# A change to a kernel

A Trainium2 kernel in Tile for eight cores. Each change is traced through the code before it is run; then its result is given, and at the end why.

## The inputs

From the reference program:

~~~python
D_MODEL = 1024
BATCH = 1
SEQ = 512
DEPTH = 1
PLE_DIM = 256
ATTN_WIDTH = D_MODEL // 2
CONV_WIDTH = D_MODEL - ATTN_WIDTH
ATTN_HEAD_DIM = 64
N_ATTN_HEADS = ATTN_WIDTH // (2 * ATTN_HEAD_DIM)
ATTN_V_DIM = 2 * ATTN_HEAD_DIM
QK_COLS = N_ATTN_HEADS * 2 * ATTN_HEAD_DIM
V_COLS = N_ATTN_HEADS * ATTN_V_DIM
IN_COLS = 2 * QK_COLS + V_COLS + 2 * CONV_WIDTH
CONV_KERNEL = 31
ROPE_THETA = 10000.0
Q_BLOCK = 128
N_PEER_HEADS = 8
N_KEYS = 128
N_EXPERTS = N_KEYS * N_KEYS
PEER_TOPK = 16
PEER_QUERY_DIM = 256
PEER_HALF = PEER_QUERY_DIM // 2
PEER_CHUNK = 128
EPS = 1e-6
kernel_name = "hymba_conv_diffattn_peer_ple"
_drawn_inputs = setup_float32
def setup_float32(seed: int = 0) -> dict:
    key = jax.random.key(0)
    ks = jax.random.split(key, 24)
    f32 = jnp.float32
    nrm = lambda k, shape, s: jax.random.normal(k, shape, f32) * s
    gain = lambda k, shape: 1.0 + 0.02 * jax.random.normal(k, shape, f32)
    L, D = DEPTH, D_MODEL
    return {
        "x": nrm(ks[0], (BATCH, SEQ, D), 1.0),
        "p": nrm(ks[1], (DEPTH, BATCH, SEQ, PLE_DIM), 1.0),
        "attn_norm_g": gain(ks[2], (L, D)),
        "w_in": nrm(ks[3], (L, D, IN_COLS), D ** -0.5),
        "lambda_q1": nrm(ks[4], (L, ATTN_HEAD_DIM), 0.1),
        "lambda_k1": nrm(ks[5], (L, ATTN_HEAD_DIM), 0.1),
        "lambda_q2": nrm(ks[6], (L, ATTN_HEAD_DIM), 0.1),
        "lambda_k2": nrm(ks[7], (L, ATTN_HEAD_DIM), 0.1),
        "subln_g": gain(ks[8], (L, ATTN_V_DIM)),
        "conv_w": nrm(ks[9], (L, CONV_KERNEL, CONV_WIDTH), CONV_KERNEL ** -0.5),
        "conv_b": nrm(ks[10], (L, CONV_WIDTH), 0.02),
        "conv_ln_g": gain(ks[11], (L, CONV_WIDTH)),
        "conv_ln_b": nrm(ks[12], (L, CONV_WIDTH), 0.02),
        "w_out": nrm(ks[13], (L, D, D), D ** -0.5),
        "ffn_norm_g": gain(ks[14], (L, D)),
        "peer_wq": nrm(ks[15], (L, D, N_PEER_HEADS * PEER_QUERY_DIM), D ** -0.5),
        "peer_keys": nrm(ks[16], (L, 2, N_KEYS, PEER_HALF), PEER_HALF ** -0.5),
        "peer_u": nrm(ks[17], (L, N_EXPERTS, D), D ** -0.5),
        "peer_v": nrm(ks[18], (L, N_EXPERTS, D), N_PEER_HEADS ** -0.5),
        "ple_norm_g": gain(ks[19], (L, D)),
        "ple_w_gate": nrm(ks[20], (L, D, D), D ** -0.5),
        "ple_w_proj": nrm(ks[21], (L, PLE_DIM, D), PLE_DIM ** -0.5),
        "final_norm_g": gain(ks[22], (D,)),
    }
def setup_float32(seed=0):
    import zlib
    import numpy as np
    out = dict(_drawn_inputs(seed))
    spreads = {}
    factors = {'subln_g': 8.811,
     'conv_ln_g': 10.033,
     'conv_ln_b': 19.228,
     'ffn_norm_g': 7.935,
     'ple_norm_g': 200.0,
     'final_norm_g': 22.378}
    for name, (base, spread) in spreads.items():
        noise = np.random.default_rng([zlib.crc32(name.encode()), seed]).standard_normal(out[name].shape)
        drawn = base * np.exp(spread * noise) if base else spread * noise
        out[name] = __import__('jax').numpy.asarray(drawn.astype(out[name].dtype))
    for name, factor in factors.items():
        out[name] = (out[name] * factor).astype(out[name].dtype)
    return out
def setup_inputs():
    return {k: jnp.asarray(v).astype(jnp.bfloat16) for k, v in setup_float32(0).items()}
~~~

## The kernel

This version passes the check below. Parts that the changes do not touch are left out, as marked.

~~~python
import numpy as np
import ml_dtypes
import concourse.bass as bass
from concourse import mybir
AL = mybir.AluOpType
# ... lines 6 to 11 stand in the diff
EIGHT = ("core_a", "core_b", "hbm")
EPS = 1e-6
BIG = 1.0e30
def input_shard_spec():
    return {
        "conv_w": (None, None, EIGHT),
        "conv_b": (None, EIGHT),
        "peer_wq": (None, None, EIGHT),
        "peer_u": (None, EIGHT, None),
        "peer_v": (None, EIGHT, None),
    }
def _tables():
    bf = ml_dtypes.bfloat16
    d, half = 64, 32
# ... lines 26 to 33 stand in the diff
    sel = np.zeros((128, 2, 32), np.float32)
    for j in range(2):
# ... lines 36 to 50 stand in the diff
            for j in range(nj):
                codes.append(i * 16 + j)
    cu = np.concatenate([np.arange(128), np.array(codes)]).astype(np.uint32)
    cu = np.tile(cu[None], (128, 1))
    sc = np.zeros((2, 128, 3), np.float32)
# ... lines 56 to 71 stand in the diff
    def after(ins_, other):
        tc.add_manual_dep(ins_.ins, other.ins.name,
                          mybir.DependencyInfo(mybir.DependencyClass.Sync, mybir.DependencyReason.DATA),
                          reason="hold a bulk load back")
    queue = []
    def bulk(out, in_, hold=None):
        d = Y.dma_start(out=out, in_=in_)
        if hold is not None:
            after(d, hold)
        elif len(queue) >= 3:
            after(d, queue[-3])
        queue.append(d)
    def exch(dst, src, pattern, gather=False, **sizes):
        with tc.collective(replica_groups=RG, shared_outs=[dst], sems=1) as cc:
            kw = dict(repeat=pattern) if gather else dict(rearrange=pattern)
            inc = cc.remote_dma_broadcast_einops(dst, src, remote_sem=cc.sems[0], sizes=sizes or None, **kw)
            cc.wait_inc(cc.sems[0], inc, acquire=[dst])
    with tc.sbuf_pool(name="const", bufs=1) as cp, \
# ... lines 90 to 92 left out
        def pmm(name="mm", shape=(128, 512), dt=F32):
            return ps.tile(list(shape), dt, name=name, tag="mm", bufs=3)
        def ptp(shape, dt=BF):
            return ps.tile(list(shape), dt, name="tp", tag="tp", bufs=1)
        def put(shape, dt=BF):
            return ps.tile(list(shape), dt, name="ut", tag="ut", bufs=2)
        def psm(shape, dt=F32, name="sm"):
            return ps.tile(list(shape), dt, name=name, tag="acc", bufs=2)
        UT = bp.tile([128, 8, 2048], BF, name="UT")
        wo = bp.tile([128, 8, 1024], BF, name="wo", tag="wog")
        wq = bp.tile([128, 8, 256], BF, name="wq")
        kyT = cp.tile([128, 2, 128], BF, name="kyT")
        h1 = bp.tile([128, 2, 256], F32, name="h1")
        oT = bp.tile([128, 8, 32], BF, name="oT")
        yR = bp.tile([64, 8, 2, 32], BF, name="yR")
        mTs = [bp.tile([128, 4, 64], BF, name="mTs%d" % c) for c in range(2)]
# ... lines 109 to 128 stand in the diff
        lamv = cp.tile([128, 4, 64], BF, name="lamv")
        slg = cp.tile([128, 128], BF, name="slg")
        fing = cp.tile([128, 256], BF, name="fing")
        lam = cp.tile([128, 2], F32, name="lam")
        nlam = cp.tile([128, 1], F32, name="nlam")
# ... lines 134 to 139 stand in the diff
        V.memset(ones[:], 1.0)
        V.memset(onesb[:], 1.0)
        def pw(ms, nm):
            rs = cp.tile(list(ms.shape), F32, name="rs" + nm)
            P.tensor_tensor(rs[:], ms, mhalf[: ms.shape[0], : ms.shape[1]], AL.pow)
            return rs
        def rstd_from(ss, scale, nm):
            ms = cp.tile([ss.shape[0], ss.shape[1]], F32, name="ms" + nm)
            V.tensor_scalar(ms[:], ss, scale, EPS, AL.mult, AL.add)
            return pw(ms[:], nm)
        uv = ins["peer_u"][0].rearrange("(a p) f -> p a f", p=128)
        ur = [None] * 16
        def load_u(a, hold=None):
            ur[a] = bp.tile([128, 1024], BF, name="uv%d" % a, tag="uv", bufs=16)
            bulk(ur[a][:], uv[:, a], hold)
        ucount = [0]
        def ugrp(n, eng, deep=False):
            for _ in range(n):
                a = ucount[0]
                ucount[0] += 1
                pu = pmm("ut2", (128, 8, 128), BF) if deep and a % 2 else put([128, 8, 128])
                for k in range(8):
                    T.transpose(pu[:, k], ur[a][:, k * 128:(k + 1) * 128], ident)
                dst = UT[:, :, a * 128:(a + 1) * 128]
                if eng == "S" or (eng == "B" and a % 2):
                    S.copy(dst, pu[:])
                else:
                    V.tensor_copy(dst, pu[:])
# ... lines 168 to 234 stand in the diff
            mx = pa.tile([128, 4], F32, name="mx")
            zz = pa.tile([128, 4], F32, name="zz")
# ... lines 237 to 252 stand in the diff
                        pts[b // 2, hk] = put([128, 4, 256]) if b < 2 else pmm("pt", (128, 4, 256), BF)
                    for k in range(4):
                        kk = hk * 4 + k
                        T.transpose(pts[b // 2, hk][:, k, (b % 2) * 128:(b % 2) * 128 + 128], xs[:, b, kk * 128:(kk + 1) * 128], ident)
            def evac_x(hb, k):
                for hk in range(2):
                    kk = hk * 4 + k
                    dst, src = aT[:, kk, hb * 256:hb * 256 + 256], pts[hb, hk][:, k]
                    if hk:
# ... lines 262 to 375 stand in the diff
                dgp = pa.tile([128, 2, 128], BF, name="dgp", bufs=2)
                for c in range(2):
# ... lines 378 to 406 stand in the diff
            pst = psm([64, 2])
# ... lines 408 to 444 stand in the diff
            V.tensor_tensor(yn[:], yn[:], pbc[:, 1:2, :].to_broadcast([128, 4, 64]), AL.subtract)
            yz = pa.tile([128, 4, 64], F32, name="yz")
            V.tensor_tensor(yz[:], yn[:], lnT[:, 0:4, None].to_broadcast([128, 4, 64]), AL.mult)
            V.tensor_tensor(yz[:], yz[:], lnT[:, 4:8, None].to_broadcast([128, 4, 64]), AL.add)
            S.activation(yt[:], yz[:], AF.Tanh)
            yc = pa.tile([128, 4, 64], BF, name="yc")
            V.scalar_tensor_tensor(yc[:], yt[:], 1.0, yz[:], AL.add, AL.mult)
# ... lines 452 to 485 stand in the diff
                src = pht[c][:].rearrange("p b (q t) -> p q b t", q=4)
                dst = mTs[c][:].rearrange("p q (b t) -> p q b t", b=2)
                if c:
                    S.copy(dst, src)
                else:
                    V.tensor_copy(dst, src)
            with tc.collective(replica_groups=RG, shared_outs=[t[:] for t in mT], sems=4) as cc:
                incs = [cc.remote_dma_broadcast_einops(mT[i][:], mTs[i // 2][:, i % 2 * 2:i % 2 * 2 + 2], remote_sem=cc.sems[i], repeat="R p q t -> S p R q t") for i in range(4)]
                for i in range(4):
                    cc.wait_inc(cc.sems[i], incs[i], acquire=[mT[i][:]])
            pk = ptp([128, 256])
            for c in range(2):
                T.transpose(pk[:, c * 128:(c + 1) * 128], kyr[:, c], ident)
            V.tensor_copy(kyT[:].rearrange("p c n -> p (c n)"), pk[:])
            ugrp(4, "B", deep=True)
        with tc.sbuf_pool(name="pb", bufs=1, reuse_waits="tile") as pb:
# ... lines 502 to 509 left out
            pqs = [pmm("pq"), pmm("pq")]
            for mq in range(4):
                for c in range(2):
                    for i in range(mq * 2, mq * 2 + 2):
                        _, q, k = ks[i]
                        m_ = T.matmul(pqs[c][:].rearrange("p (j r i) -> p j r i", j=4, r=8), wq[:, k, c * 128:(c + 1) * 128], mvc[mq // 2][q], start=i == 0, stop=i == 7)
                        first = first or m_
            for c in range(2):
                for hb in range(2):
# ... lines 519 to 625 left out
            def onehots(ix, u):
# ... lines 627 to 630 left out
                V.tensor_tensor(oh2[:], iotE[:], ix[:, 1:2, ts_].to_broadcast([128, 128, 16]), AL.is_equal)
                V.tensor_tensor(oh2[:], oh2[:], ix[:, 2:3, ts_].to_broadcast([128, 128, 16]), AL.mult)
                return oh1, oh2
            def g_mm(Gs, u, oh, part):
                oh1, oh2 = oh
                for t0 in range(part * 8, part * 8 + 8, 4):
                    pg = put([128, 4, 128], F32)
                    for t in range(4):
                        T.matmul(pg[:, t], oh2[:, :, t0 + t], oh1[:, :, t0 + t], start=True, stop=True)
                    S.copy(Gs[:, :, u * 16 + t0:u * 16 + t0 + 4].rearrange("p e t -> p t e"), pg[:])
            Gr = []
            def send_g(Gs):
                g = pb.tile([128, 8, 16, 32], BF, name="Gr", bufs=2)
                exch(g[:].rearrange("p r e t -> p r (e t)"), Gs[:].rearrange("p (s e) t -> p s (e t)", s=8), "R p S f -> S p R f")
                Gr.append(g)
            topk_a(0)
            a_tile(0)
            ugrp(1, "S")
            a_tile(1)
            ugrp(1, "S")
            topk_b(0)
            a_tile(2)
            ugrp(1, "S")
            topk_a(1)
            a_tile(3)
            ugrp(1, "S")
            val0 = topk_c(0)
            topk_b(1)
            a_tile(4)
            ugrp(1, "S")
            a_tile(5)
            ix0 = send_ix(val0)
            ugrp(1, "S")
# ... lines 664 to 670 stand in the diff
            a_tile(9)
            ix1 = send_ix(val1)
            Gs0 = pb.tile([128, 128, 32], BF, name="Gs", bufs=1)
            g_mm(Gs0, 0, oa, 0)
            a_tile(10)
# ... lines 676 to 683 left out
            ppt = ptp([128, 2, 64])
            for k in range(2):
                T.transpose(ppt[:, k], po[:, k * 128:(k + 1) * 128], ident[0:64, 0:64])
            pT2 = pb.tile([128, 2, 64], BF, name="pT2")
            S.copy(pT2[:], ppt[:])
# ... lines 689 to 694 left out
            pe_ = pmm("pe_", (128, 2, 256))
            for b in range(2):
                for k in range(2):
                    for dq in range(4):
                        T.matmul(pe_[dq * 32:dq * 32 + 32, b], pT2[:, k, b * 32:b * 32 + 32], wp[:, k, dq * 256:dq * 256 + 256],
                                 start=k == 0, stop=k == 1, tile_position=(0, dq * 32))
# ... lines 701 to 739 left out
            def reduce_y(j):
# ... lines 741 to 743 left out
                for dq in range(4):
                    src = yrr[j][dq // 2][:, dq % 2 * 256:dq % 2 * 256 + 256] if j == 3 else yrr[j][:, dq * 256:dq * 256 + 256]
# ... lines 746 to 793 left out
            def fin4(b):
# ... lines 795 to 803 left out
                with tc.collective(replica_groups=RG, shared_outs=[ogs[0][:], ogs[1][:]], sems=2) as cc:
                    incs = [cc.remote_dma_broadcast_einops(ogs[c][:], ofs[c][:], remote_sem=cc.sems[c], repeat="R p d -> S p R d") for c in range(2)]
# ... lines 806 to 846 left out
~~~

## The check

Each version is built for the chip and then run in the instruction-level simulator with its race detector on. The run must end, and the outputs must be finite and agree with the reference within bounds. A version can fail by a data race, a semaphore race, a deadlock, NaN or inf, wrong values, a read of memory that it has not written, or a refusal by the build. The simulator fills memory that was never written with NaN and refuses most reads of bytes that still belong to an earlier tile. Tile gives a tile its slot at its first write; tiles of one tag take their slots in the order in which the code first writes them, while other ready work may be reordered; a deadlock over slots is found when the kernel is built.

## Change 1, to the kernel above

~~~diff
--- before.py
+++ after.py
@@ -6,6 +6,7 @@
 AF = mybir.ActivationFunctionType
 BF = mybir.dt.bfloat16
 F32 = mybir.dt.float32
+F16 = mybir.dt.float16
 U32 = mybir.dt.uint32
 AX = mybir.AxisListType
 RG = [list(range(8))]
@@ -26,8 +27,8 @@
     inv = 1.0 / (10000.0 ** (np.arange(half, dtype=np.float32) * 2.0 / d))
     ang = np.arange(512, dtype=np.float32)[None, :] * inv[:, None].astype(np.float32)
     cos, sin = np.cos(ang), np.sin(ang)
-    cs = np.stack([np.tile(cos, (4, 1)), np.concatenate([-sin, sin, -sin, sin])], axis=1)
-    cs = cs.astype(np.float32)
+    tab = 16.0 * np.concatenate([cos, sin, -sin, np.ones((1, 512), np.float32)]).T
+    tab = tab.reshape(4, 128, 97).transpose(1, 0, 2).astype(np.float16)
     perm = np.zeros((128, 128), np.float32)
     for i in range(128):
         perm[i ^ 32, i] = 1.0
@@ -36,15 +37,14 @@
         for p in range(128):
             sel[p, j, j * 16 + p % 16] = 1.0
     ident = np.eye(128, dtype=np.float32)
-    id2 = np.concatenate([np.eye(64), np.eye(64)], axis=0)
     iot = np.tile(np.arange(128, dtype=np.float32)[None], (128, 1))
     ir = np.tile(np.repeat(np.arange(16, dtype=np.float32), 16)[None], (128, 1))
-    tri = np.where(np.arange(128)[None] <= np.arange(128)[:, None], 0.0, BIG)
+    tri = np.where(np.arange(128)[None] <= np.arange(128)[:, None], 0.0, -BIG)
     pair = np.zeros((128, 128), np.float32)
     for a in range(128):
         for b in range(128):
             pair[a, b] = 1.0 if a % 32 == b % 32 else 0.0
-    cb = np.concatenate([ident, perm, sel.reshape(128, 64), id2, iot, ir, tri, pair], axis=1).astype(bf)
+    cb = np.concatenate([ident, perm, tri, sel.reshape(128, 64), iot, ir, pair], axis=1).astype(bf)
     codes = []
     for i0, ni, nj in CAND:
         for i in range(i0, i0 + ni):
@@ -56,16 +56,16 @@
     for s in range(2):
         sc[s, :, 0] = s
         sc[s, :, 1] = 1 - s
-        sc[s, :, 2] = 0.0 if s else BIG
-    return cs, cb, cu, sc
+        sc[s, :, 2] = 0.0 if s else -BIG
+    return tab, cb, cu, sc
 CAND = [(0, 1, 16), (1, 1, 8), (2, 2, 5), (4, 4, 3), (8, 8, 1)]
 NC = sum(a * b for _, a, b in CAND)
 def kernel(tc, ins, outs):
     nc = tc.nc
     V, S, P, T, Y = nc.vector, nc.scalar, nc.gpsimd, nc.tensor, nc.sync
     ET = mybir.EngineType
-    cs_n, cb_n, cu_n, sc_n = _tables()
-    cs_d = nc.inline_tensor(cs_n, "t_cs")
+    tab_n, cb_n, cu_n, sc_n = _tables()
+    tab_d = nc.inline_tensor(tab_n, "t_tab")
     cb_d = nc.inline_tensor(cb_n, "t_cb")
     cu_d = nc.inline_tensor(cu_n, "t_cu")
     sc_d = nc.inline_tensor(sc_n, "t_sc")
@@ -109,20 +109,23 @@
         mT = [bp.tile([128, 8, 2, 64], BF, name="mT%d" % c) for c in range(4)]
         xo = bp.tile([128, 2, 256], BF, name="xo")
         iotE = bp.tile([128, 128, 16], BF, name="iotE")
-        cb = cp.tile([128, 1024], BF, name="cb")
+        cb = cp.tile([128, 960], BF, name="cb")
         cf = cp.tile([128, 256], F32, name="cf")
         cu = cp.tile([128, 128 + NC], U32, name="cu")
-        ident, perm, sel = cb[:, 0:128], cb[:, 128:256], cb[:, 256:320].rearrange("p (j t) -> p j t", j=2)
-        id2, iot, ir = cb[:, 320:384], cb[:, 384:512], cb[:, 512:768].rearrange("p (r k) -> p r k", r=16)
-        tri = cb[:, 768:896]
+        ident, perm, tri = cb[:, 0:128], cb[:, 128:256], cb[:, 256:384]
+        sel = cb[:, 384:448].rearrange("p (j t) -> p j t", j=2)
+        iot, ir = cb[:, 448:576], cb[:, 576:832].rearrange("p (r k) -> p r k", r=16)
+        id2 = cp.tile([128, 64], BF, name="id2")
+        wz = cp.tile([128, 256], BF, name="wz")
+        id16 = cp.tile([128, 128], F16, name="id16")
         pair, identf = cf[:, 0:128], cf[:, 128:256]
         ones = cp.tile([128, 128], F32, name="ones")
         onesb = cp.tile([128, 1], BF, name="onesb")
+        epst = cp.tile([128, 4], F32, name="epst")
         mhalf = cp.tile([128, 4], F32, name="mhalf")
         vrow = cp.tile([8, 128], BF, name="vrow")
         vrow2 = cp.tile([24, 128], BF, name="vrow2")
         junk0 = cp.tile([128, 4], F32, name="junk0")
-        epst = cp.tile([128, 1], F32, name="epst")
         gT = cp.tile([128, 32], F32, name="gT")
         lnT = gT[:, 24:32]
         gB = cp.tile([128, 2, 256], BF, name="gB")
@@ -134,6 +137,7 @@
         sc = cp.tile([128, 3], F32, name="sc")
         cbb = cp.tile([128, 1], BF, name="cbb")
         cbf = cp.tile([128, 1], F32, name="cbf")
+        V.memset(wz[:].bitcast(U32), 0)
         V.memset(mhalf[:], -0.5)
         V.memset(epst[:], EPS)
         V.memset(vrow2[:].bitcast(U32), 0)
@@ -168,67 +172,64 @@
         with tc.sbuf_pool(name="pa", bufs=1) as pa:
             xs = pa.tile([128, 4, 1024], BF, name="xs")
             W = pa.tile([128, 8, 512], BF, name="W")
-            cst = pa.tile([128, 2, 512], F32, name="cst")
-            mk = pa.tile([128, 2, 512], BF, name="mk")
-            U = pa.tile([128, 2, 286], BF, name="U")
-            V.memset(U[:].bitcast(U32), 0)
-            V.memset(mk[:, :, 256:512], 0.0)
+            tab = pa.tile([128, 4, 97], F16, name="tab")
+            tabx = pa.tile([128, 4, 257], F16, name="tabx")
+            ctr = pa.tile([128, 4, 257], F16, name="ctr")
+            mk = pa.tile([128, 512], BF, name="mk")
+            U = pa.tile([128, 544], BF, name="U")
             xv = ins["x"][0]
-            S.dma_start(out=cb[:, 0:256], in_=cb_d[:, 0:256])
+            for b in range(4):
+                Y.dma_start(out=xs[:, b], in_=xv[b * 128:b * 128 + 128, :])
+            S.dma_start(out=cb[:, 0:384], in_=cb_d[:, 0:384])
             S.dma_start(out=vrow[0:8], in_=ins["attn_norm_g"][0].rearrange("(k p) -> k p", p=128))
             S.activation(junk0[:], mhalf[:], AF.Square)
+            V.memset(U[:].bitcast(U32), 0)
+            s_pe = T.partition_id() % 2
+            s_dv = V.partition_id() % 2
+            warm = psm((128, 256), name="warm")
+            def keep_warm(n, src=None):
+                src = cb if src is None else src
+                for i in range(n):
+                    T.matmul(warm[:], src[:, 0:128], src[:, 0:256], start=True, stop=True)
+            keep_warm(7, wz)
             pv_ = ptp([128, 8])
             T.transpose(pv_[:], vrow[:], ident[0:8, 0:8])
-            warm = psm((128, 256), name="warm")
-            def keep_warm(n):
-                for i in range(n):
-                    T.matmul(warm[:], cb[:, 0:128], cb[:, 0:256], start=True, stop=True)
-            keep_warm(18)
             pid = Y.partition_id()
             s_ = pid % 2
             h_ = pid // 2
-            for b in range(4):
-                off = s_ * 256 + b * 128 if b < 2 else (1 - s_) * 256 + (b - 2) * 128
-                Y.dma_start(out=xs[:, b], in_=xv[bass.ds(off, 128), :])
             wv = ins["w_in"][0].rearrange("(k p) c -> p k c", p=128)
-            Y.dma_start(out=W[:, :, 128:256], in_=wv[:, :, bass.ds(h_ * 128 + 512, 128)])
-            Y.dma_start(out=W[:, :, 0:128], in_=wv[:, :, bass.ds(h_ * 128, 128)])
-            Y.dma_start(out=cst[:, :, 0:256], in_=cs_d[:, :, bass.ds(s_ * 256, 256)])
-            Y.dma_start(out=W[:, :, 448:512], in_=wv[:, :, bass.ds(pid * 64 + 2048, 64)])
-            Y.dma_start(out=W[:, :, 384:448], in_=wv[:, :, bass.ds(pid * 64 + 1536, 64)])
-            Y.dma_start(out=cst[:, :, 256:512], in_=cs_d[:, :, bass.ds((1 - s_) * 256, 256)])
-            Y.dma_start(out=sc[:], in_=sc_d[bass.ds(s_, 1), :, :].rearrange("o p b -> (o p) b"))
             Y.dma_start(out=vrow2[0:15], in_=ins["conv_w"][0].rearrange("k c -> (k c)")[0:1920].rearrange("(k p) -> k p", p=128))
             Y.dma_start(out=vrow2[15:16, 0:64], in_=ins["conv_w"][0, 30:31, :])
             Y.dma_start(out=vrow2[16:20], in_=ins["conv_ln_g"][0].rearrange("(k p) -> k p", p=128))
             Y.dma_start(out=vrow2[20:24], in_=ins["conv_ln_b"][0].rearrange("(k p) -> k p", p=128))
-            Y.dma_start(out=cb[:, 256:1024], in_=cb_d[:, 256:1024])
+            Y.dma_start(out=tab[:], in_=tab_d[:, :, :])
+            Y.dma_start(out=W[:, :, 128:256], in_=wv[:, :, bass.ds(h_ * 128 + 512, 128)])
+            Y.dma_start(out=W[:, :, 0:128], in_=wv[:, :, bass.ds(h_ * 128, 128)])
+            Y.dma_start(out=sc[:], in_=sc_d[bass.ds(s_, 1), :, :].rearrange("o p b -> (o p) b"))
+            Y.dma_start(out=W[:, :, 448:512], in_=wv[:, :, bass.ds(pid * 64 + 2048, 64)])
+            Y.dma_start(out=W[:, :, 384:448], in_=wv[:, :, bass.ds(pid * 64 + 1536, 64)])
             Y.dma_start(out=W[:, :, 256:384], in_=wv[:, :, bass.ds(h_ * 128 + 1024, 128)])
+            for i, n in enumerate(["lambda_q1", "lambda_k1", "lambda_q2", "lambda_k2"]):
+                Y.dma_start(out=lamv[:, i], in_=ins[n][0:1, :].to_broadcast([128, 64]))
+            Y.dma_start(out=slg[:], in_=ins["subln_g"][0:1, :].to_broadcast([128, 128]))
             Y.dma_start(out=cbb[0:64], in_=ins["conv_b"][0].rearrange("(c o) -> c o", o=1))
             Y.dma_start(out=cbb[64:128], in_=ins["conv_b"][0].rearrange("(c o) -> c o", o=1))
+            wov = ins["w_out"][0].rearrange("(k p) c -> p k c", p=128)
+            for k in range(4):
+                bulk(wo[:, k], wov[:, k])
             load_u(0)
-            load_u(1)
-            for i, n in enumerate(["ffn_norm_g", "ple_norm_g"]):
-                Y.dma_start(out=gB[:, i], in_=ins[n][0].rearrange("(q c) -> q c", q=4)[:, None, :].to_broadcast([4, 32, 256]))
-            load_u(2)
-            x2 = xv.rearrange("(b t) d -> t b d", b=2)
-            for dq in range(4):
-                Y.dma_start(out=xo[dq * 32:dq * 32 + 32], in_=x2[bass.ds(pid * 32, 32), :, dq * 256:dq * 256 + 256])
-            load_u(3)
-            wov = ins["w_out"][0].rearrange("(k p) c -> p k c", p=128)
-            for k in range(3):
-                bulk(wo[:, k], wov[:, k])
-            kyr = pa.tile([128, 2, 128], BF, name="kyr")
-            ss = pa.tile([128, 8], F32, name="ss")
+            ss = pa.tile([128, 4], F32, name="ss")
             msx = pa.tile([128, 4], F32, name="msx")
             rsx = pa.tile([128, 4], F32, name="rsx")
             junk = pa.tile([128, 1024], BF, name="junk")
             junk2 = pa.tile([128, 1024], BF, name="junk2")
             aT = pa.tile([128, 8, 512], BF, name="aT")
+            cs = pa.tile([128, 2, 512], F16, name="cs")
+            rr = pa.tile([128, 512], F16, name="rr")
+            u1 = pa.tile([128, 768], BF, name="u1")
+            u2 = pa.tile([128, 768], BF, name="u2")
             qk = pa.tile([128, 768], BF, name="qk")
-            zb = pa.tile([128, 768], BF, name="zb")
-            t1 = pa.tile([128, 768], F32, name="t1")
-            t2 = pa.tile([128, 768], F32, name="t2")
+            pccn = pa.tile([128, 512], F32, name="pccn")
             th = pa.tile([64, 512], F32, name="th")
             vt = pa.tile([128, 4, 128], BF, name="vt")
             D = pa.tile([128, 16, 64], BF, name="D")
@@ -237,16 +238,10 @@
             rz = pa.tile([128, 4], F32, name="rz")
             on = pa.tile([128, 2, 128], BF, name="on")
             ys = pa.tile([128, 256], BF, name="ys")
+            kyr = pa.tile([128, 2, 128], BF, name="kyr")
             pes = []
             pts = {}
             korder = (0, 4, 1, 5, 2, 6, 3, 7)
-            def finish_norm(b, two=False):
-                P.tensor_tensor(msx[:, b:b + 1], ss[:, b:b + 1], epst[:], AL.add)
-                if two:
-                    P.tensor_tensor(msx[:, b:b + 1], msx[:, b:b + 1], ss[:, b + 1:b + 2], AL.add)
-                P.tensor_tensor(rsx[:, b:b + 1], msx[:, b:b + 1], mhalf[:, 0:1], AL.pow)
-            def scale_x(b):
-                V.tensor_scalar(xs[:, b], xs[:, b], rsx[:, b:b + 1], None, AL.mult)
             def transpose_x(b):
                 for hk in range(2):
                     if b % 2 == 0:
@@ -262,114 +257,127 @@
                         S.activation(dst, src, AF.Copy, scale=gT[:, kk:kk + 1])
                     else:
                         V.tensor_scalar(dst, src, gT[:, kk:kk + 1], None, AL.mult)
-            def proj(out, c0, c1, t0, t1_, ks_=korder):
+            def sq_act(b):
+                S.activation(junk[:], xs[:, b], AF.Square, scale=0.03125, accum_out=ss[:, b:b + 1])
+            def sq_dve(b):
+                V.scalar_tensor_tensor(junk2[:], xs[:, b], 1.0 / 1024, xs[:, b], AL.mult, AL.mult, accum_out=ss[:, b:b + 1])
+            def norm_x(hb):
+                r = slice(hb * 2, hb * 2 + 2)
+                P.tensor_tensor(msx[:, r], ss[:, r], epst[:, 0:2], AL.add)
+                P.tensor_tensor(rsx[:, r], msx[:, r], mhalf[:, 0:2], AL.pow)
+            def proj(out, c0, c1, toks, ks_=korder):
                 for k in ks_:
-                    T.matmul(out, W[:, k, c0:c1], aT[:, k, t0:t1_], start=k == 0, stop=k == 7)
-            S.activation(junk[:], xs[:, 0], AF.Square, scale=0.03125, accum_out=ss[:, 0:1])
-            finish_norm(0)
+                    T.matmul(out, W[:, k, c0:c1], aT[:, k, toks], start=k == 0, stop=k == 7)
+            def tables(hb):
+                csP = put([128, 2, 256], F32)
+                for b in (2 * hb, 2 * hb + 1):
+                    V.tensor_scalar(ctr[:, b], tabx[:, b], rsx[:, b:b + 1], None, AL.mult)
+                    t = (b % 2) * 128
+                    for dst, lt in ((csP[:, 0, t:t + 128], ctr[:, b, 0:128]), (csP[:, 1, t:t + 128], ctr[:, b, 128:256]),
+                                    (rrP[:, b * 128:b * 128 + 128], ctr[:, b, 256:257].to_broadcast([128, 128]))):
+                        T.matmul(dst, lt, id16[:], start=True, stop=True)
+                S.copy(cs[:, :, hb * 256:hb * 256 + 256], csP[:])
+            def rot(tb, src, c0):
+                n = src.shape[-1]
+                V.tensor_tensor(u1[:, c0:c0 + n], src, tb[:, 0], AL.mult)
+                V.tensor_tensor(u2[:, c0:c0 + n], src, tb[:, 1], AL.mult)
+            def rope(out, c0):
+                n = out.shape[-1]
+                T.matmul(out, ident, u1[:, c0:c0 + n], start=True, stop=False)
+                T.matmul(out, perm, u2[:, c0:c0 + n], start=False, stop=True)
+                S.copy(qk[:, c0:c0 + n], out)
+            sq_act(0)
             V.tensor_copy(gT[:, 0:8], pv_[:])
-            V.scalar_tensor_tensor(junk2[:], xs[:, 1], 1.0 / 1024, xs[:, 1], AL.mult, AL.mult, accum_out=ss[:, 1:2])
-            finish_norm(1)
-            S.activation(junk[:], xs[:, 2], AF.Square, scale=0.03125, accum_out=ss[:, 2:3])
-            finish_norm(2)
-            scale_x(0)
-            transpose_x(0)
-            V.scalar_tensor_tensor(junk2[:, 0:512], xs[:, 3, 0:512], 1.0 / 1024, xs[:, 3, 0:512], AL.mult, AL.mult, accum_out=ss[:, 3:4])
-            S.activation(junk[:, 0:512], xs[:, 3, 512:1024], AF.Square, scale=0.03125, accum_out=ss[:, 4:5])
-            finish_norm(3, two=True)
-            for i, n in enumerate(["lambda_q1", "lambda_k1", "lambda_q2", "lambda_k2"]):
-                P.dma_start(out=lamv[:, i], in_=ins[n][0:1, :].to_broadcast([128, 64]))
-            P.dma_start(out=slg[:], in_=ins["subln_g"][0:1, :].to_broadcast([128, 128]))
-            scale_x(1)
-            transpose_x(1)
-            scale_x(2)
-            transpose_x(2)
-            pz1 = pmm("pz")
-            evac_x(0, 0)
-            evac_x(0, 1)
-            proj(pz1[:, 256:512], 128, 256, 0, 256, korder[0:4])
-            scale_x(3)
-            transpose_x(3)
-            evac_x(0, 2)
-            evac_x(0, 3)
-            proj(pz1[:, 256:512], 128, 256, 0, 256, korder[4:8])
-            proj(pz1[:, 0:256], 0, 128, 0, 256)
+            V.tensor_copy(id16[:], ident)
+            V.tensor_tensor(id2[:], ident[:, 0:64], ident[:, 64:128], AL.add)
+            sq_dve(1)
+            norm_x(0)
+            V.tensor_copy(tabx[:, :, 0:128].rearrange("p b (r i) -> p b r i", r=4), tab[:, :, None, 0:32].to_broadcast([128, 4, 4, 32]))
+            V.tensor_copy(tabx[:, :, 128:256].rearrange("p b (r i) -> p b r i", r=2), tab[:, :, None, 32:96].to_broadcast([128, 4, 2, 64]))
+            V.tensor_copy(tabx[:, :, 256:257], tab[:, :, 96:97])
+            for b in range(4):
+                transpose_x(b)
+            pv2 = ptp([128, 24])
+            T.transpose(pv2[:], vrow2[:], ident[0:24, 0:24])
+            for k in range(4):
+                evac_x(0, k)
+            S.activation(gT[:, 8:24], pv2[:, 0:16], AF.Copy, scale=0.03125)
+            S.activation(gT[:, 24:32], pv2[:, 16:24], AF.Copy, scale=0.5)
+            rrP = ptp([128, 512], F32)
+            pk = pmm("pk")
+            proj(pk[:, 0:256], 128, 256, slice(0, 256))
             for k in range(4):
                 evac_x(1, k)
-            pz2 = psm((128, 256), name="pz2")
-            proj(pz2[:], 128, 256, 256, 512)
-            S.activation(zb[:, 0:256], pz1[:, 0:256], AF.Copy, scale=-0.125)
-            S.copy(zb[:, 256:512], pz1[:, 256:512])
-            S.copy(zb[:, 512:768], pz2[:])
-            P.memset(mk[:, 0, 128:256], BIG)
-            P.memset(mk[:, 1, 0:128], 0.0)
-            P.tensor_copy(mk[:, 0, 0:128], tri)
-            P.tensor_copy(mk[:, 1, 128:256], tri)
-            V.tensor_scalar(mk[:, :, 256:512], mk[:, :, 256:512], sc[:, 2:3], None, AL.add)
-            V.scalar_tensor_tensor(t1[:, 0:256], pz1[:, 0:256], -0.125, cst[:, 0, 0:256], AL.mult, AL.mult)
-            V.tensor_tensor(t1[:, 256:512], pz1[:, 256:512], cst[:, 0, 0:256], AL.mult)
+            sq_dve(2)
+            sq_act(3)
+            norm_x(1)
+            tables(0)
+            proj(pk[:, 256:512], 128, 256, slice(256, 512))
+            rot(cs[:, :, 0:256], pk[:, 0:256], 256)
+            tables(1)
+            pq = psm((128, 256), name="pq")
+            proj(pq[:], 0, 128, bass.ds(s_pe * 256, 256))
+            P.tensor_tensor(D[:], id2[:, None, :].to_broadcast([128, 16, 64]), gT[:, 8:24, None].to_broadcast([128, 16, 64]), AL.mult)
+            P.memset(mk[:, 0:128], 0.0)
+            P.memset(mk[:, 256:384], 0.0)
+            P.tensor_scalar(mk[:, 256:384], mk[:, 256:384], sc[:, 2:3], None, AL.add)
+            P.tensor_scalar(mk[:, 128:256], tri, sc[:, 1:2], None, AL.mult)
+            P.tensor_scalar(mk[:, 384:512], tri, sc[:, 0:1], sc[:, 2:3], AL.mult, AL.add)
+            rot(cs[:, :, 256:512], pk[:, 256:512], 512)
+            rot(cs[:, :, bass.ds(s_dv * 256, 256)], pq[:], 0)
+            S.copy(rr[:], rrP[:])
+            rk = pmm("rk")
+            rope(rk[:, 0:256], 256)
             pcc = pmm("pcc")
-            proj(pcc[:], 384, 512, 0, 512, korder[0:2])
-            pr1 = pmm("pr")
-            T.matmul(pr1[:], perm, zb[:, 0:512], start=True, stop=True)
-            proj(pcc[:], 384, 512, 0, 512, korder[2:4])
-            pr2 = psm((128, 256), name="pr2")
-            T.matmul(pr2[:], perm, zb[:, 512:768], start=True, stop=True)
-            proj(pcc[:], 384, 512, 0, 512, korder[4:6])
-            pv2 = ptp([128, 24])
-            T.transpose(pv2[:], vrow2[:], ident[0:24, 0:24])
-            S.activation(gT[:, 8:24], pv2[:, 0:16], AF.Copy, scale=0.5)
-            P.tensor_tensor(D[:], id2[:, None, :].to_broadcast([128, 16, 64]), gT[:, 8:24, None].to_broadcast([128, 16, 64]), AL.mult)
-            proj(pcc[:], 384, 512, 0, 512, korder[6:8])
+            proj(pcc[:], 384, 512, slice(0, 512), korder[0:4])
+            rope(rk[:, 256:512], 512)
+            rq = psm((128, 256), name="rq")
+            rope(rq[:], 0)
+            proj(pcc[:], 384, 512, slice(0, 512), korder[4:8])
+            V.tensor_tensor(pccn[:], pcc[:], rr[:], AL.mult)
+            S.activation(th[:], pccn[64:128, :], AF.Tanh, scale=0.03125)
+            pvv = put((128, 4, 128), F32)
+            def v_mm(b):
+                for k in range(8):
+                    T.matmul(pvv[:, b], aT[:, k, b * 128:(b + 1) * 128], W[:, k, 256:384], start=k == 0, stop=k == 7)
+            def score_mm(b, c, tile):
+                T.matmul(tile[:, 0:384 + 128 * b], qk[c * 64:c * 64 + 64, b * 128:(b + 1) * 128], qk[c * 64:c * 64 + 64, 256:640 + 128 * b], start=True, stop=True)
+            def soft(b, c, tile):
+                i = b * 2 + c
+                n = 384 + 128 * b
+                sm = pa.tile([128, 512], F32, name="sm_", bufs=4)
+                V.tensor_tensor_reduce(sm[:, 0:n], tile[:, 0:n], mk[:, 512 - n:512] if b == 0 else mk[:], -0.125 / 256, 3.0e38, AL.add, AL.min, mx[:, i:i + 1])
+                pe = pa.tile([128, 512], BF, name="pe", bufs=4)
+                S.activation(pe[:, 0:n], sm[:, 0:n], AF.Exp, bias=mx[:, i:i + 1], scale=-1.0, accum_out=zz[:, i:i + 1])
+                pes.append(pe)
+            pS = [pmm("pS"), put([128, 512], F32), pmm("pS"), pmm("pS")]
+            for i in range(3):
+                score_mm(i // 2, i % 2, pS[i])
+            v_mm(0)
+            soft(0, 0, pS[0])
+            V.scalar_tensor_tensor(U[0:64, 30:542], th[:], 1.0, pccn[0:64, :], AL.add, AL.mult)
+            V.tensor_copy(U[64:128, 0:541], U[0:64, 1:542])
+            soft(0, 1, pS[1])
+            score_mm(1, 1, pS[3])
+            pyc = psm((128, 256), name="pyc")
+            for t in range(16):
+                for b in range(2):
+                    T.matmul(pyc[b * 64:b * 64 + 64, :], D[:, t], U[:, b * 256 + 2 * t:b * 256 + 2 * t + 256], start=t == 0, stop=t == 15)
+            soft(1, 0, pS[2])
+            soft(1, 1, pS[3])
             lj = pa.tile([128, 64], F32, name="lj")
             for i in range(2):
                 V.scalar_tensor_tensor(lj[:], lamv[:, 2 * i], 1.0, lamv[:, 2 * i + 1], AL.mult, AL.mult, accum_out=lam[:, i:i + 1])
             S.activation(lam[:], lam[:], AF.Exp)
             V.tensor_scalar(slg[:], slg[:], 0.8, None, AL.mult)
-            V.tensor_tensor(t2[:, 0:512].rearrange("p (a t) -> p a t", a=2), pr1[:].rearrange("p (a t) -> p a t", a=2),
-                            cst[:, 1, None, 0:256].to_broadcast([128, 2, 256]), AL.mult)
-            V.tensor_tensor(t1[:, 512:768], pz2[:], cst[:, 0, 256:512], AL.mult)
-            V.tensor_tensor(qk[:, 0:512], t1[:, 0:512], t2[:, 0:512], AL.add)
-            V.tensor_tensor(t2[:, 512:768], pr2[:], cst[:, 1, 256:512], AL.mult)
-            V.tensor_tensor(qk[:, 512:768], t1[:, 512:768], t2[:, 512:768], AL.add)
-            V.scalar_tensor_tensor(nlam[:], lam[:, 1:2], -0.2, lam[:, 0:1], AL.add, AL.subtract)
-            S.activation(th[:], pcc[64:128, :], AF.Tanh, scale=0.5)
-            S.activation(gT[:, 24:32], pv2[:, 16:24], AF.Copy, scale=0.5)
-            pvv = put((128, 4, 128), F32)
-            def v_mm(b):
-                for k in range(8):
-                    T.matmul(pvv[:, b], aT[:, k, b * 128:(b + 1) * 128], W[:, k, 256:384], start=k == 0, stop=k == 7)
-            v_mm(0)
-            def score_mm(b, c, tile):
-                T.matmul(tile[:], qk[c * 64:c * 64 + 64, b * 128:(b + 1) * 128], qk[c * 64:c * 64 + 64, 256:768], start=True, stop=True)
-            def soft(b, c, tile):
-                i = b * 2 + c
-                sm = pa.tile([128, 512], F32, name="sm_", bufs=4)
-                V.tensor_tensor_reduce(sm[:], tile[:], mk[:, b], 1.0, 3.0e38, AL.add, AL.min, mx[:, i:i + 1])
-                pe = pa.tile([128, 512], BF, name="pe", bufs=4)
-                S.activation(pe[:], sm[:], AF.Exp, bias=mx[:, i:i + 1], scale=-1.0, accum_out=zz[:, i:i + 1])
-                pes.append(pe)
-            V.scalar_tensor_tensor(U[0:64, :, 30:286], th[:].rearrange("p (b t) -> p b t", b=2), 1.0,
-                                   pcc[0:64, :].rearrange("p (b t) -> p b t", b=2), AL.add, AL.mult)
-            for b in range(2):
-                V.tensor_scalar(U[0:64, b, 0:30], U[0:64, 1 - b, 256:286], sc[0:64, b:b + 1], None, AL.mult)
-            V.tensor_copy(U[64:128, :, 0:285], U[0:64, :, 1:286])
-            pS = [pmm("pS"), put([128, 512], F32), pmm("pS"), pmm("pS")]
-            for i in range(3):
-                score_mm(i // 2, i % 2, pS[i])
-            v_mm(1)
-            score_mm(1, 1, pS[3])
-            pyc = psm((128, 256), name="pyc")
-            for t in range(16):
-                for b in range(2):
-                    T.matmul(pyc[b * 64:b * 64 + 64, :], D[:, t], U[:, b, 2 * t:2 * t + 256], start=t == 0, stop=t == 15)
-            for i in range(4):
-                soft(i // 2, i % 2, pS[i])
             V.tensor_copy(cbf[:], cbb[:])
             V.tensor_scalar(ys[:], pyc[:], cbf[:], None, AL.add)
             exch(yR[:], ys[:], "R (h p) (S i) -> S p R h i", h=2, S=8)
-            v_mm(2)
-            v_mm(3)
+            for k in range(4, 8):
+                bulk(wo[:, k], wov[:, k])
+            for b in range(1, 4):
+                v_mm(b)
+            V.scalar_tensor_tensor(nlam[:], lam[:, 1:2], -0.2, lam[:, 0:1], AL.add, AL.subtract)
             def combine(b):
                 V.reciprocal(rz[:, 2 * b:2 * b + 2], zz[:, 2 * b:2 * b + 2])
                 V.tensor_tensor(rz[:, 2 * b + 1:2 * b + 2], rz[:, 2 * b + 1:2 * b + 2], nlam[:], AL.mult)
@@ -378,29 +386,35 @@
                     V.tensor_scalar(dgp[:, c], ident, rz[:, 2 * b + c:2 * b + c + 1], None, AL.mult)
                 return dgp
             def tr_p(b, dgp, pT):
-                for kb in range(4):
+                for kb in range(3 + b):
                     for c in range(2):
                         T.matmul(pT[:, kb], pes[2 * b + c][:, kb * 128:(kb + 1) * 128], dgp[:, c], start=c == 0, stop=c == 1)
                 return pa.tile([128, 4, 128], BF, name="pcT", bufs=2)
             so = pa.tile([128, 2], F32, name="so")
+            mso = pa.tile([128, 2], F32, name="mso")
+            ro = pa.tile([128, 2], F32, name="ro")
             def pv_mm(b, pcT):
                 pO = pmm("pO", (128, 128))
-                for kb in range(4):
-                    T.matmul(pO[:], pcT[:, kb], vt[:, kb], start=kb == 0, stop=kb == 3)
-                S.activation(junk[:, b * 128:b * 128 + 128], pO[:], AF.Square, accum_out=so[:, b:b + 1])
+                for kb in range(3 + b):
+                    T.matmul(pO[:], pcT[:, kb], vt[:, kb], start=kb == 0, stop=kb == 2 + b)
+                S.activation(junk[:, b * 128:b * 128 + 128], pO[:], AF.Square, scale=128 ** -0.5, accum_out=so[:, b:b + 1])
+                P.tensor_tensor(mso[:, b:b + 1], so[:, b:b + 1], epst[:, 0:1], AL.add)
+                P.tensor_tensor(ro[:, b:b + 1], mso[:, b:b + 1], mhalf[:, 0:1], AL.pow)
                 return pO
             dg0 = combine(0)
             pT0 = ptp((128, 4, 128), F32)
             pcT0 = tr_p(0, dg0, pT0)
-            S.copy(vt[:], pvv[:])
+            V.tensor_tensor(vt[:], pvv[:], rsx[:, :, None].to_broadcast([128, 4, 128]), AL.mult)
             dg1 = combine(1)
-            S.copy(pcT0[:], pT0[:])
+            S.copy(pcT0[:, 0:3], pT0[:, 0:3])
             pT1 = pmm("pT1", (128, 4, 128))
             pcT1 = tr_p(1, dg1, pT1)
+            S.copy(pcT1[:], pT1[:])
+            pO0 = pv_mm(0, pcT0)
+            pO1 = pv_mm(1, pcT1)
             yF = pa.tile([128, 4, 2, 32], BF, name="yF")
-            got = V.tensor_copy(yF[0:64], yR[:, 0::2])
-            V.tensor_copy(yF[64:128, :, 0], yR[:, 1::2, 1])
-            V.tensor_copy(yF[64:128, :, 1], yR[:, 1::2, 0])
+            V.tensor_copy(yF[0:64], yR[:, 0::2])
+            V.tensor_copy(yF[64:128], yR[:, 1::2])
             yv = yF[:].rearrange("p k b i -> p k (b i)")
             yq = pa.tile([128, 4, 64], BF, name="yq")
             V.tensor_tensor(yq[:], yv, yv, AL.mult)
@@ -408,37 +422,36 @@
             for w, src in ((0, yv), (1, yq)):
                 for k in range(4):
                     T.matmul(pst[:, w:w + 1], src[:, k], onesb[:], start=k == 0, stop=k == 3)
-            pO0 = pv_mm(0, pcT0)
-            S.copy(pcT1[:], pT1[:])
-            for k in range(3, 8):
-                bulk(wo[:, k], wov[:, k], got if k == 3 else None)
-            for a in range(4, 7):
-                load_u(a)
-            bulk(kyr[:], ins["peer_keys"][0].rearrange("c n d -> n c d"))
-            pO1 = pv_mm(1, pcT1)
-            ugrp(2, "S")
+            oTs = pa.tile([128, 256], BF, name="oTs")
+            pTo = ptp([128, 256])
             st = pa.tile([64, 4], F32, name="st")
             V.tensor_scalar(st[:, 0:2], pst[:], 1.0 / 512, None, AL.mult)
             V.scalar_tensor_tensor(st[:, 2:3], st[:, 0:1], st[:, 0:1], st[:, 1:2], AL.mult, AL.subtract)
+            for b, pO in ((0, pO0), (1, pO1)):
+                V.scalar_tensor_tensor(on[:, b], pO[:], ro[:, b:b + 1], slg[:], AL.mult, AL.mult)
+                T.transpose(pTo[:, b * 128:b * 128 + 128], on[:, b], ident)
+            send = S.copy(oTs[:], pTo[:])
             rl = rstd_from(st[:, 2:3], -1.0, "ln")
-            ro = rstd_from(so[:], 1.0 / 128, "o")
-            V.tensor_copy(cf[:, 0:128], cb[:, 896:1024])
+            exch(oT[:], oTs[:], "R p (S i) -> S p R i", S=8)
+            Y.dma_start(out=cb[:, 384:960], in_=cb_d[:, 384:960])
+            x2 = xv.rearrange("(b t) d -> t b d", b=2)
+            for dq in range(4):
+                Y.dma_start(out=xo[dq * 32:dq * 32 + 32], in_=x2[bass.ds(pid * 32, 32), :, dq * 256:dq * 256 + 256])
+            for i, n in enumerate(["ffn_norm_g", "ple_norm_g"]):
+                Y.dma_start(out=gB[:, i], in_=ins[n][0].rearrange("(q c) -> q c", q=4)[:, None, :].to_broadcast([4, 32, 256]))
+            bulk(kyr[:], ins["peer_keys"][0].rearrange("c n d -> n c d"), send)
+            bulk(wq[:], ins["peer_wq"][0].rearrange("(k p) c -> p k c", p=128))
+            for a in range(1, 7):
+                load_u(a)
             V.tensor_copy(cf[:, 128:256], ident)
             dg = pa.tile([64, 2, 64], F32, name="dg")
             V.tensor_scalar(dg[:, 0], identf[0:64, 0:64], rl[:], None, AL.mult)
             V.tensor_scalar(dg[:, 1], dg[:, 0], st[:, 0:1], None, AL.mult)
+            warm = psm((128, 256), name="warm")
             pbc = psm([128, 2, 64])
             T.matmul(pbc[:].rearrange("p a t -> p (a t)"), ones[0:64, :], dg[:].rearrange("p a t -> p (a t)"), start=True, stop=True)
-            for b, pO in ((0, pO0), (1, pO1)):
-                V.scalar_tensor_tensor(on[:, b], pO[:], ro[:, b:b + 1], slg[:], AL.mult, AL.mult)
-            oTs = pa.tile([128, 256], BF, name="oTs")
-            pTo = ptp([128, 256])
-            T.transpose(pTo[:, 0:128], on[:, 0], ident)
-            T.transpose(pTo[:, 128:256], on[:, 1], ident)
-            S.copy(oTs[:], pTo[:])
-            warm = psm((128, 256), name="warm")
-            keep_warm(9)
-            exch(oT[:], oTs[:], "R p (S i) -> S p R i", S=8)
+            keep_warm(6)
+            V.tensor_copy(cf[:, 0:128], cb[:, 832:960])
             yn = pa.tile([128, 4, 64], F32, name="yn")
             yt = pa.tile([128, 4, 64], F32, name="yt")
             V.tensor_tensor(yn[:], yv, pbc[:, 0:1, :].to_broadcast([128, 4, 64]), AL.mult)
@@ -452,34 +465,34 @@
             ugrp(2, "B")
             P.tensor_copy(iotE[:], iot[:, :, None].to_broadcast([128, 128, 16]))
             oTv = oT[:].rearrange("p (h s) i -> p h (s i)", s=2)
-            first_ph = None
             phs = [pmm("ph", (128, 256)) for b in range(2)]
+            for b in range(2):
+                T.matmul(phs[b][:], ident, xo[:, b], start=True, stop=False)
             for kh in range(2):
                 for b in range(2):
                     for k in range(kh * 4, kh * 4 + 4):
                         lt = oTv[:, k] if k < 4 else yc[:, k - 4]
                         for dq in range(4):
-                            m_ = T.matmul(phs[b][dq * 32:dq * 32 + 32, :], lt[:, b * 32:b * 32 + 32], wo[:, k, dq * 256:dq * 256 + 256],
-                                          start=k == 0, stop=k == 7, tile_position=(0, dq * 32))
-                            first_ph = first_ph or m_
-            bulk(wq[:], ins["peer_wq"][0].rearrange("(k p) c -> p k c", p=128), first_ph)
+                            T.matmul(phs[b][dq * 32:dq * 32 + 32, :], lt[:, b * 32:b * 32 + 32], wo[:, k, dq * 256:dq * 256 + 256],
+                                     start=False, stop=k == 7, tile_position=(0, dq * 32))
             bulk(cu[:], cu_d[:, :])
             for a in range(7, 9):
                 load_u(a)
             sh = pa.tile([128, 2], F32, name="sh")
             hn = pa.tile([128, 2, 256], BF, name="hn")
+            rh = []
+            pss = psm([128, 2])
             for b in range(2):
-                V.tensor_tensor(h1[:, b], phs[b][:], xo[:, b], AL.add)
-                V.scalar_tensor_tensor(junk[:, b * 256:b * 256 + 256], h1[:, b], 1.0, h1[:, b], AL.mult, AL.mult, accum_out=sh[:, b:b + 1])
-            pss = psm([128, 2])
-            T.matmul(pss[:], pair, sh[:], start=True, stop=True)
-            V.tensor_tensor(hn[:, 0], h1[:, 0], gB[:, 0], AL.mult)
-            rh = rstd_from(pss[:], 1.0 / 1024, "h")
-            V.tensor_tensor(hn[:, 1], h1[:, 1], gB[:, 0], AL.mult)
+                S.activation(junk[:, b * 256:b * 256 + 256], phs[b][:], AF.Square, scale=0.03125, accum_out=sh[:, b:b + 1])
+                T.matmul(pss[:, b:b + 1], pair, sh[:, b:b + 1], start=True, stop=True)
+                V.tensor_tensor(hn[:, b], phs[b][:], gB[:, 0], AL.mult)
+                rh.append(rstd_from(pss[:, b:b + 1], 1.0, "h%d" % b))
+            for b in range(2):
+                V.tensor_copy(h1[:, b], phs[b][:])
             drh = pa.tile([128, 2, 128], BF, name="drh")
             pht = [pmm("pht", (128, 2, 128)) for c in range(2)]
             for b in range(2):
-                V.tensor_scalar(drh[:, b], ident, rh[:, b:b + 1], None, AL.mult)
+                V.tensor_scalar(drh[:, b], ident, rh[b][:], None, AL.mult)
             for c in range(2):
                 for b in range(2):
                     T.matmul(pht[c][:, b], hn[:, b, c * 128:(c + 1) * 128], drh[:, b], start=True, stop=True)
@@ -664,7 +677,9 @@
             a_tile(6)
             ugrp(1, "S")
             a_tile(7)
+            ugrp(1, "S")
             a_tile(8)
+            ugrp(1, "S")
             oa = onehots(ix0, 0)
             val1 = topk_c(1)
             ob = onehots(ix0, 1)
~~~

### Trace

1. Hunks in the diff's order.
   - A float16 dtype is added. `cs_n` becomes `tab_n` (128×4×97, f16, times 16). `cb` is reordered to 960 columns, `tri` and `sc[2]` change sign, and `id2` leaves the table.
   - Tiles `id2`, `wz`, `id16` are new, and `epst` becomes [128,4]. `wz` gets a memset.
   - In `pa`, `tab`, `tabx`, `ctr`, `cs`, `rr`, `u1`, `u2`, `pccn` replace `cst`, `zb`, `t1`, `t2`. `mk` becomes [128,512] and `U` [128,544]. Tokens are loaded in natural order and bulk loads move.
   - Norm, projection, rotary and conv are rewritten. PSUM tags touched: `ut` (`csP`), `tp` (`rrP`), `mm` (`pk`, `rk`), `acc` (`pq`, `rq`).
   - Scores use 384 or 512 keys. `vt` takes the scale `rsx`. `ro` is computed on `P`. The `yF` swap goes.
   - The `cb` tail, `xo`, `gB`, `kyr`, `wq` and `u` 1–6 load after `send`. `keep_warm(6)` replaces 9.
   - `phs` starts with an identity matmul of `xo`, and the h norm is done per b.
   - `ugrp(2,"S")` is removed in `pa`, and two `ugrp(1,"S")` are added after `a_tile(7)` and `a_tile(8)`.

2. Table layout. The concatenation gives 32+32+32+1 = 97 rows by 512. Transpose, `reshape(4,128,97)` and `transpose(1,0,2)` put token b*128+p at [p,b]. The `cb` columns are 128+128+128+64+128+256+128 = 960: `tri` 256:384, `sel` 384:448, `iot` 448:576, `ir` 576:832, `pair` 832:960. The views and `cb[:, 832:960]` agree. `ident[:, 0:64] + ident[:, 64:128]` gives eye(64) twice, which is the old `id2`.

3. Rotary signs: does applying the table before `perm` flip them? `perm` gives out[p] = u2[p^32]. The old factor was -sin for p<32, so row p+32 must now hold -sin. `tab[..., 32:96]` is [sin, -sin], so rows 32..63 hold -sin and rows 0..31 hold sin, as needed. `ident` and `perm` accumulate in one group (`start=True, stop=False`, then `start=False, stop=True`) with nothing else in that bank between them.

4. `tables(hb)`. `ctr[:, b]` is 16·table·rsx with tokens on partitions. A matmul against `id16` transposes it, both operands f16. The step-0 stationary operand broadcasts 16·rsx to all rows of `rrP`. `csP` is 2·256·4 = 2048 bytes, one bank, and so is `rrP`. Does each `start=True` in the shared bank damage earlier columns? The Trainium skill's PSUM page says the first matmul clears written bits and not data, and each of these groups is one matmul. `tables(0)` covers `rrP` 0:256 and `tables(1)` 256:512, before `S.copy(rr[:], rrP[:])`. Every byte is written.

5. Norm. `sq_act(0)`, `sq_dve(1)`, then `norm_x(0)` reads `ss[:, 0:2]`. `sq_dve(2)`, `sq_act(3)`, then `norm_x(1)` reads 2:4. Both forms yield x²/1024. `epst[:, 0:2]` and `mhalf[:, 0:2]` match in width. `aT` now holds x·g unnormalised. q and k regain rsx through `cs`, v through `vt`, and conv through `rr`. None is missed.

6. Query selection. `proj(pq[:], 0, 128, bass.ds(s_pe * 256, 256))` reads `aT` at 0 or 256, inside 512. `cs[:, :, bass.ds(s_dv * 256, 256)]` selects the same tokens. In `rot` only `src` is in PSUM, so there is one PSUM tensor input. Both ids come from the engine that uses them.

7. Mask. For s=0, b=1, `mk` is 0 | tri | -BIG | -BIG: query block 1, correct. For s=1, b=1 it is 0 | 0 | 0 | tri: block 3. For b=0 the slice is `mk[:, 128:512]`: s=0 gives tri, -BIG, -BIG and s=1 gives 0, 0, tri, for blocks 0 and 2. BIG times 0 stays finite. The added product scaled by -0.125/256 turns -BIG into about +4.9e26, so `min` ignores it and Exp with scale -1 gives 0. This needs the scale to act on the sum of both inputs. The old call had 1.0 and cannot show it, but the sign change of `tri` fits only that reading. The 16·16 factor cancels.

8. Key ranges. For b=0, `qk[..., 256:640]` is 384 keys, `pe[:, 0:384]` is written, `tr_p` reads kb 0..2, `S.copy(pcT0[:, 0:3], ...)` follows, and `pv_mm` stops at kb==2. For b=1 there are four blocks and the stop is at 3. Unwritten column block 3 is never read.

9. Conv. `pccn` is 16·value, tanh scale 1/32 gives value/2, and taps scaled 0.03125 are 0.5/16. `U[0:64, 30:542]` is 512 wide. The last trip b=1, t=15 reads 286:542. Upper column 541 is not covered by the shifted copy 0:541: is it NaN? `V.memset(U[:].bitcast(U32), 0)` wrote it, and its weight row is the zeroed tap 31. Token blocks are now natural on every core, so the unswapped `yF[64:128]` from `yR[:, 1::2]` is right. `th` and `pccn[0:64]` both start in quadrant 0.

10. PSUM slots by first write.
    - `ut` (2): two `pts`, `csP`, `csP`, `pS[1]`, `pvv`. The `evac_x(0,k)` reads precede the first `csP`. Both `csP` are copied out before `pS[1]`.
    - `mm` (3): `pt`, `pt`, `pk`, `rk`, `pcc`, `pS[0]`, `pS[2]`, `pS[3]`, `pT1`, `pO0`, `pO1`. `rk` needs `evac_x(1,k)`. `pS[0]` needs both k rotations. `pS[2]` needs both `rope` copies. `pS[3]` needs `pccn`. Every releasing read stands earlier.
    - `tp` (1): `pv_`, `pv2`, `rrP`, `pT0`, `pTo`, `pk`, strictly one after another.
    - `acc` (2): `warm`, `pq`, `rq`, `pyc`, `pst`, `pbc`, `warm`, `pss`. The second `warm` is created before `pbc` but first written after it, so order stays sound.
    - No cycle shows.

11. Bank sharing. `proj(pk[:, 256:512])` is written before `rot(..., pk[:, 0:256], 256)` in code. `pss[:, 0:1]` is read by `V` while `pss[:, 1:2]` is later written by `T`, and `phs` is read by `S` and `V`. The tile dependency tracker orders two engines within a bank, so no collision follows.

12. `phs`. The identity matmul covers 128 partitions, clears and then sets the bits in all four quadrants. The 32-row matmuls use `start=False` and accumulate on `xo`. That is the old `h1 = phs + xo`. Square at 1/32 per element, summed by `pair`, is the mean of squares, so scale 1.0 in `rstd_from` is right. `pht[1]` needs a `phs` slot, released by `V.tensor_copy(h1[:, b], ...)`, which waits for nothing in `pht`.

13. Moved loads. The first read of the `cb` tail is `cf[:, 0:128]`, then `iotE`: both after the DMA. `gB`, `xo` and `kyr` are likewise read later. `wo` 0..3 and 4..7 are complete before `phs`. `bulk(kyr, ..., send)` waits for a copy that depends on no later bulk load.

14. `ugrp` count: 2+2+4+7 before and 2+4+9 after in the printed lines, both 15. By the end of `pa` six chunks are consumed and nine `load_u` are issued. Hidden loads that reuse tag `uv` would find two slots freed later. Those lines are left out. Any hidden use of `epst`, `rh` or `first_ph` cannot be checked either.

15. Space: about 13.9 KB added against 13.0 KB removed, so growth is about 1 KiB. `P.tensor_scalar` operands `mk`, `tri`, `sc` are all in SBUF, legal for that engine.

16. Weighing. No printed line gives a certain fault. The riskiest new access is the runtime slice of `aT` and `cs` with the natural-order mask, closed by `mk[:, 512 - n:512] if b == 0 else mk[:]` matching both halves. Remaining doubt lies in the scale argument of the reduce and in hidden `uv` reuse. A pass is expected.

Verdict before the run: it passes the check (chance of passing: 76 in 100).

### Result

The version passed the check.

## Why change 1 passed

A near version read memory that it had not written, or went out of bounds:

~~~text
concourse.bass_interp.WorkerFailure: Worker process crashed during simulation: 1 (exit code 1), 2 (exit code 1), 3 (exit code 1), 4 (exit code 1), 5 (exit code 1), 6 (exit code 1), 7 (exit code 1), 8 (exit code 1)
Worker 1 raised RuntimeError: Attempt to read data for sbuf tensor UT_105 (id: 6) accessed memory that's uninitialized
(The other workers' errors are in this exception's `raised`, and on stderr.)
~~~

From that version to this one:

~~~diff
--- before.py
+++ after.py
@@ -678,5 +678,7 @@
             ugrp(1, "S")
             a_tile(7)
+            ugrp(1, "S")
             a_tile(8)
+            ugrp(1, "S")
             oa = onehots(ix0, 0)
             val1 = topk_c(1)
~~~

`UT` has 2048 columns, filled 128 at a time, so it needs sixteen transposed groups. Each call of `ugrp` advances `ucount[0]` and writes one group per trip through `dst = UT[:, :, a * 128:(a + 1) * 128]`. The change deletes `ugrp(2, "S")` from the attention part, which removes two groups. The two new `ugrp(1, "S")` calls after `a_tile(7)` and `a_tile(8)` put them back.

Printed calls give 2+2+4+7 = 15 groups before the change and 2+4+9 = 15 after it. The sixteenth must lie in lines left out, since the earlier kernel passes.

The near version lacks exactly those two calls, so its printed count is 13. Its run stopped with "Attempt to read data for sbuf tensor UT_105 ... uninitialized". The message names neither the reading instruction nor the columns. Likely an `a_tile` call reads the last two groups, columns 1792 to 2047, which nobody wrote; the body of `a_tile` is left out.

The deciding rule is the check's own: a version can fail by a read of memory that it has not written, as the near version did at its read of `UT`. The shape and counter in the code fix how many groups are needed. The pass also shows that the two groups arrive before their first reader in the simulator.

On a chip. No chip run of this version is shown, and a pass in the simulator leaves that open.

The trace in hindsight. Step 14 holds the deciding count, "both 15", and its terms recount correctly. It compares only the two versions and never sets 15 against the sixteen groups `UT` needs, nor names `UT` as the buffer left unwritten by a shortfall. Its missing sixteenth group rests on left-out lines.



Step 7 guessed how the reduce applies its scale. The pass settles that reading for the simulator, as it does the hidden uses of `epst`, `rh` and `first_ph` and the possible late freeing of `uv` slots in step 14. Step 16 ranked the mask and runtime slices as the riskiest place, while the near run failed on two transposed groups that had been removed and not put back.

To carry over. When a change moves calls that fill a buffer through a running counter, total the calls against the buffer's full width, and check that each moved piece still precedes its first reader.
